# A change to a kernel

A Trainium2 kernel in Tile. Each change is traced through the code before it is run; then its result is given, and at the end why.

## The inputs

From the reference program:

~~~python
D_MODEL = 1024
BATCH = 1
SEQ = 128
DEPTH = 2
DEC_BATCH = 1
DEC_SEQ = 512
PAST_LEN = 256
GRID_W = 64
N_MIXERS = 2
N_NA_LAYERS = (DEPTH + 1) // 2
N_SSM_LAYERS = DEPTH // 2
NA_HEADS = 16
HEAD_DIM = D_MODEL // NA_HEADS
ATTN_SCALE = HEAD_DIM ** -0.5
WIN_R = 8
WIN_C = 16
Q_BLOCK_C = 16
KEY_BLOCK_C = 2 * WIN_C
ATTN_Q_BLOCK = 128
SSM_GROUP = 16
SSM_GROUPS = D_MODEL // SSM_GROUP
SSM_STATE = 64
N_DIR = 2
D_FF = -(-8 * D_MODEL // (3 * 256)) * 256
N_MOD = 6
EPS = 1e-6
kernel_name = "hybrid_natten_s5_diffusion_step"
~~~

The reference program's inputs, by name, type and shape:

~~~text
x_prompt: float32 [1, 128, 1024]
x_sample: float32 [1, 512, 1024]
cache_k: float32 [1, 1, 256, 16, 64]
cache_v: float32 [1, 1, 256, 16, 64]
state_ssm_re: float32 [1, 1, 2, 64, 64]
state_ssm_im: float32 [1, 1, 2, 64, 64]
c: float32 [1, 1024]
c_ctx: float32 [1024]
norm_mix: float32 [2, 1024]
norm_ffn: float32 [2, 1024]
ada_w: float32 [2, 1024, 6144]
ada_b: float32 [2, 6144]
na_w_qkv: float32 [1, 1024, 3072]
na_w_o: float32 [1, 1024, 1024]
na_q_gain: float32 [1, 64]
na_k_gain: float32 [1, 64]
na_rpb: float32 [1, 16, 15, 31]
ssm_lambda_re: float32 [1, 2, 64, 64]
ssm_lambda_im: float32 [1, 2, 64, 64]
ssm_log_step: float32 [1, 2, 64]
ssm_b_re: float32 [1, 2, 64, 64, 16]
ssm_b_im: float32 [1, 2, 64, 64, 16]
ssm_c_re: float32 [1, 2, 64, 16, 64]
ssm_c_im: float32 [1, 2, 64, 16, 64]
ssm_d: float32 [1, 1024]
ssm_w_glu: float32 [1, 1024, 2048]
ffn_w1: float32 [2, 1024, 2816]
ffn_w3: float32 [2, 1024, 2816]
ffn_w2: float32 [2, 2816, 1024]
~~~

## The kernel

This version passes the check below. Parts that the changes do not touch are left out, as marked.

~~~python
# ... lines 1 to 3 stand in the diff
import concourse.bass as bass
import concourse.tile as tile
from concourse import mybir
from concourse.masks import make_identity
F32 = mybir.dt.float32
F32R = mybir.dt.float32r
BF16 = mybir.dt.bfloat16
F16 = mybir.dt.float16
I32 = mybir.dt.int32
# ... lines 13 to 15 left out
PSUM = bass.MemoryType.PSUM
DRAM = bass.MemoryType.DRAM
P = 128
D = 1024
KT = D // P
NTOK = 640
HALF = 320
NCTX = 128
HEADS = 16
HD = 64
NPAIR = HEADS // 2
# ... lines 27 to 31 left out
GROUPS = 64
GC = 16
TC = 8
GT = P // GC
NST = 64
NCOL = 81
WROW = 82
NPW = 9
LC = 16
# ... lines 41 to 50 left out
BW = 2 * 648 + 16
NP = 96
SH, SC, GA = 0, 1, 2
# ... lines 54 to 56 left out
JOB = 40
def tail_order(n, tail=4):
    r = [(m, h) for m in range(n - tail) for h in range(2)]
    return r + [(m, h) for h in range(2) for m in range(n - tail, n)]
def head_order(n, head=2):
    return [(m, h) for h in range(2) for m in range(head)] + [(m, h) for m in range(head, n) for h in range(2)]
def psplit(ap):
    v = ap.rearrange("p (t j) -> p t j", j=LC + LL)
    return ((0, v[:, :, 0:LC]), (1, v[:, :, LC:]))
class Kernel:
    def __init__(self, tc, a, o, dbg=None, stop=None):
        self.tc, self.nc, self.a, self.o, self.dbg, self.stop = tc, tc.nc, a, o, dbg or {}, stop
    def load_w(self, src, nk):
        nc = self.nc
        raw = self.wraw.tile([P, KT, P], F32, tag="wraw", name="wraw")
        nc.sync.dma_start(raw[:, :nk, :], src)
        pool, tag = self.wsets[self.wi % len(self.wsets)]
        self.wi += 1
        wh = pool.tile([P, KT, P], F32R, tag="wh" + tag, name="wh")
        wl = pool.tile([P, KT, P], F32R, tag="wl" + tag, name="wl")
        nc.scalar.activation(wh[:, :nk, :], raw[:, :nk, :], AF.Copy)
        nc.vector.tensor_tensor(wl[:, :nk, :], raw[:, :nk, :], wh[:, :nk, :], op=ALU.subtract)
        return wh, wl
    def wpool(self, es, name, raw, sets):
        self.wraw = es.enter_context(self.tc.tile_pool(name=name + "r", bufs=raw, side="right", reuse_waits="tile"))
        p = es.enter_context(self.tc.tile_pool(name=name, bufs=1, side="right", reuse_waits="tile"))
        self.wsets = [(p, f"{name}{i}") for i in range(sets)]
        self.wi = 0
    def htiles(self, raw=False):
        tiles = [[self.hp.tile([P, 4 * 648], F32R, tag=tag, name=tag) for _ in range(2)] for tag in ("hh", "hl")]
        parts = [[t[k // 4][:, (k % 4) * 648 : (k % 4) * 648 + NTOK] for k in range(KT)] for t in tiles]
        return (parts, tiles) if raw else parts
    def btiles(self, n):
        parts = []
        for _ in range(2):
# ... lines 92 to 104 stand in the diff
        nc.scalar.activation(r0, ms, AF.Abs_reciprocal_sqrt, bias=self.eps, scale=1.0 / dim)
        t = pool.tile([P, n], F32, tag="rs_b", name="rs_b", bufs=1)
        nc.scalar.activation(t, r0, AF.Square)
        nc.vector.scalar_tensor_tensor(t, ms, dim * EPS, t, op0=ALU.add, op1=ALU.mult)
        nc.vector.tensor_scalar(t, t, -0.5 / dim, 1.5, op0=ALU.mult, op1=ALU.add)
        if mult is None:
            nc.vector.tensor_tensor(r0, t, r0, op=ALU.mult)
        else:
            nc.vector.scalar_tensor_tensor(r0, t, mult, r0, op0=ALU.mult, op1=ALU.mult)
        return r0
    def ada(self, layer, which, fts):
        nc = self.nc
        for ft in fts:
            raw = self.adap.tile([P, D], F32, tag="adaw", name="adaw")
            nc.sync.dma_start(raw, self.a["ada"][layer, which * KT + ft])
            for cond in range(2):
                junk = self.adap.tile([P, D], BF16, tag="adaj", name="adaj", bufs=1)
                nc.vector.scalar_tensor_tensor(
                    junk, raw, 1.0, self.cs[:, cond, :], op0=ALU.mult, op1=ALU.mult,
                    accum_out=self.macc[:, layer, which, ft, cond : cond + 1],
                )
            b = self.adab[:, layer, which, ft : ft + 1]
            dst = self.mod[:, layer, which, ft, :]
            src = self.macc[:, layer, which, ft, :]
            if which in (1, 4):
                gn = self.normg[:, layer, which // 3, ft : ft + 1]
                nc.vector.tensor_scalar(dst, src, b, 1.0, op0=ALU.add, op1=ALU.add)
                nc.vector.tensor_scalar(dst, dst, gn, None, op0=ALU.mult)
            else:
                nc.vector.tensor_scalar(dst, src, b, None, op0=ALU.add)
    def modcol(self, layer, which, ft, cond):
        return self.mod[:, layer, which, ft, cond : cond + 1]
# ... lines 137 to 141 left out
            s = self.npool.tile([P, HALF], F32, tag="xr", name="sq", bufs=4)
# ... lines 143 to 146 left out
        t = self.npool.tile([P, HALF], F32, tag="xr", name="xr", bufs=4)
        nc.vector.tensor_tensor(t, x, rs, op=ALU.mult)
        for c, ti in segs(t):
# ... lines 150 to 154 left out
    def split(self, hi, lo, x):
        self.nc.scalar.activation(hi, x, AF.Copy)
        self.nc.vector.tensor_tensor(lo, x, hi, op=ALU.subtract)
    def norm_ms(self, acc):
        ms = self.aux.tile([P, HALF], F32, tag="aux", name="ms")
        self.nc.tensor.matmul(ms, self.ones, acc, start=True, stop=True)
        return ms
    def norm_split(self, half, ms, xsrc, hh, hl, layer, sub, segs):
        c0 = half * HALF
        rs = self.rstd(self.npool, ms, HALF, float(D))
        for k in range(KT):
            h = self.modulate(xsrc(k, c0), rs, layer, sub, k, segs)
            self.split(hh[k][:, c0 : c0 + HALF], hl[k][:, c0 : c0 + HALF], h)
# ... lines 168 to 170 left out
        for (c, xi), (_, pi) in zip(psplit(xs), psplit(ps)):
# ... lines 172 to 177 left out
    def run(self):
        tc, nc, a = self.tc, self.nc, self.a
        with ExitStack() as es:
            pool = lambda name, bufs=1, **kw: es.enter_context(tc.tile_pool(name=name, bufs=bufs, **kw))
            cp = pool("const")
            self.dp = pool("dp", space=DRAM)
# ... lines 184 to 192 left out
            x0 = self.xp.tile([P, KT, NTOK], F32, tag="x", name="x0")
            self.cs = cp.tile([P, 2, D], F32, name="cs")
            self.adab = cp.tile([P, 2, 6, KT], F32, name="adab")
            nc.sync.dma_start(self.adab, a["ada_b"])
            self.normg = cp.tile([P, 2, 2, KT], F32, name="normg")
            nc.sync.dma_start(self.normg, a["norms"])
            self.macc = cp.tile([P, 2, 6, KT, 2], F32, name="macc")
# ... lines 200 to 217 stand in the diff
                self.ffn(0)
# ... lines 219 to 231 stand in the diff
                self.bg = iter(())
                self.ffn(1)
    def attention_layer(self, x0):
# ... lines 235 to 242 stand in the diff
            self.gain = self.ap.tile([P, P], F32, name="gain", bufs=1)
            self.gcol = self.ap.tile([P, 2], F32, name="gcol", bufs=1)
            self.mhalf = self.ap.tile([P, 8], F32, name="mhalf", bufs=1)
            nc.gpsimd.memset(self.mhalf, -0.5)
            self.h = self.htiles()
            jobs = [("qk", 0), ("v", 0), ("qk", 1)]
            for c in range(1, NPAIR // 2):
                jobs += [("qk", 2 * c), ("v", c), ("qk", 2 * c + 1)]
            self.jobs = iter(jobs)
# ... lines 252 to 272 stand in the diff
                        at += 1
                    if 0 <= i + 1 < n:
                        self.weigh(st[i + 1])
                    while at < to:
                        next(fill, None)
                        at += 1
                    if 0 <= i < n:
                        self.values(st[i], st.get(i - 1))
                    if i >= 0 and i % 10 in (1, 4, 7):
                        w = next(ada, None)
                        if w:
                            with tc.issue_after(self.mark.ins):
                                self.ada(0, w[0], (w[1],))
# ... lines 286 to 293 stand in the diff
        ct = self.ap.tile([P, KT, 2], F32, name="condt", bufs=1)
        nc.sync.dma_start(ct, a["cond_t"])
        cr = self.ap.tile([1, 2 * D], F32, tag="vp", name="condr", bufs=3)
        nc.sync.dma_start(cr, a["cond"])
        for k in range(0, KT, 2):
            nc.sync.dma_start(x0[:, k : k + 2, :], a["x_old"][:, k : k + 2, :])
        nc.sync.dma_start(self.gain, a["kgain"].broadcast_to([P, P]))
# ... lines 301 to 303 left out
        for i in range(4):
            ps = self.psT.tile([P, 512], F32, tag="pt", name="csps")
            nc.tensor.matmul(ps, self.ones[0:1, :], cr[:, i * 512 : (i + 1) * 512], start=True, stop=True)
            nc.scalar.activation(self.cs.rearrange("p c d -> p (c d)")[:, i * 512 : (i + 1) * 512], ps, AF.Silu)
        ms = [self.psS.tile([P, 512], F32, tag="s", name="ms") for _ in range(2)]
        for k in range(KT):
            sq = self.ap.tile([P, 2, NTOK], F32, tag="qkl", name="sq0")[:, 0, :]
            nc.scalar.activation(sq, x0[:, k, :], AF.Square)
            for i in range(2):
                nc.tensor.matmul(ms[i][:, :HALF], self.ones, sq[:, i * HALF : (i + 1) * HALF], start=(k == 0), stop=(k == KT - 1))
        self.ada(0, SC, range(2))
        sh = [self.mm.tile([P, 512], F32, tag="mm", name="shps") for _ in range(2)]
        for k in range(KT):
            raw = self.ap.tile([P, D], F32, tag="vp", name="adas", bufs=3)
            nc.sync.dma_start(raw, a["ada_sh"][k])
            for i in range(2):
                nc.tensor.matmul(sh[i][:2, :], ct[:, k, :], raw[:, i * 512 : (i + 1) * 512], start=(k == 0), stop=(k == KT - 1))
# ... lines 321 to 323 left out
        for i in range(2):
            nc.scalar.activation(row[:, i, :], sh[i][:2, :], AF.Copy)
        for k in range(KT):
            nc.tensor.transpose(tp[:, 2 * k : 2 * k + 2], row[:, k // 4, (k % 4) * P : (k % 4 + 1) * P], self.ident[:2, :2])
        nc.vector.tensor_tensor(
            self.mod[:, 0, SH], tp[:, : 2 * KT].rearrange("p (k c) -> p k c", c=2),
            self.adab[:, 0, SH].unsqueeze(2).broadcast_to([P, KT, 2]), op=ALU.add,
        )
        rs = self.ap.tile([P, 2, NTOK], F32, tag="qkh", name="rs0")
        r, t = rs[:, 0, :], rs[:, 1, :]
        for i in range(2):
            c = slice(i * HALF, (i + 1) * HALF)
            nc.scalar.activation(r[:, c], ms[i][:, :HALF], AF.Abs_reciprocal_sqrt, bias=self.eps, scale=1.0 / D)
            nc.scalar.activation(t[:, c], r[:, c], AF.Square)
            nc.vector.scalar_tensor_tensor(t[:, c], ms[i][:, :HALF], D * EPS, t[:, c], op0=ALU.add, op1=ALU.mult)
            nc.vector.tensor_scalar(t[:, c], t[:, c], -0.5 / D, 1.5, op0=ALU.mult, op1=ALU.add)
            nc.vector.tensor_tensor(r[:, c], t[:, c], r[:, c], op=ALU.mult)
        for k in range(KT):
# ... lines 342 to 349 stand in the diff
            for c, cols in ((0, slice(0, NCTX)), (1, slice(NCTX, NTOK))):
                nc.vector.tensor_scalar(
                    x0[:, k, cols], x0[:, k, cols], self.modcol(0, SC, k, c), self.modcol(0, SH, k, c), op0=ALU.mult, op1=ALU.add
                )
            self.split(h[0][k], h[1][k], x0[:, k, :])
            for t in range(5):
                self.token_matmuls(ps[t][:, :256], t, w, k)
        self.fetch()
        n = [self.qk_norm(ps[t][:, :256], 1) for t in range(2)]
        for t in range(5):
            self.qk_store(n.pop(0), t, 1, 0)
            if t < 3:
                n.append(self.qk_norm(ps[t + 2][:, :256], 1))
    def fetch(self):
        job = next(self.jobs, None)
        if job is None:
            return
        src = self.a["w_qk" if job[0] == "qk" else "w_v"][job[1]]
        w = [self.load_w(src[i], KT) for i in range(2)]
        v = lambda ap: ap.rearrange("p a b -> p (a b)").rearrange("p (k n) -> p k n", n=256)
        self.jw.append((job, [[v(w[i][part]) for i in range(2)] for part in range(2)]))
# ... lines 371 to 376 left out
    def projections(self, n):
        late = []
        for _ in range(n):
            self.fetch()
            (kind, i), w = self.jw.pop(0)
            if kind == "qk":
                self.jqk[i] = [self.ap.tile([P, 2, NTOK], F32R, tag=tag, name=tag) for tag in ("qkh", "qkl")]
            else:
                for pr in range(2):
                    self.jv[2 * i + pr] = self.ap.tile([P, 3, 10, P], BF16, tag="vp", name="vp", bufs=3)
            for t0, n in ((0, 2), (2, 2), (4, 1)):
                ps = self.mm.tile([P, 512], F32, tag="mm", name="qkps")
                for t in range(t0, t0 + n):
                    for k in range(KT):
                        self.token_matmuls(ps[:, (t - t0) * 256 : (t - t0 + 1) * 256], t, w, k)
                        yield
                    if late:
                        self.qk_store(*late.pop())
                if kind == "qk":
                    late.append((self.qk_norm(ps[:, : n * 256], n), t0, n, i))
                else:
                    self.v_split(i, ps[:, : n * 256].rearrange("p (t h d) -> p t h d", h=2, d=P), t0, n)
            if kind == "v":
                for pr in range(2):
                    self.v_rest(2 * i + pr)
        for _ in range(8):
            yield
        self.qk_store(*late.pop())
# ... lines 405 to 416 left out
        nc.vector.tensor_tensor(v(y), v(ps), ss.unsqueeze(2).broadcast_to([P, g, HD]), op=ALU.mult)
        return y
    def qk_store(self, y, t0, n, hp):
# ... lines 420 to 428 left out
        for i in range(2):
            hi, lo = (d[:, i, t0 * P : (t0 + n) * P] for d in self.jqk[hp])
            src, g = tq[:, i * n * P : (i + 1) * n * P], self.gcol[:, i : i + 1]
# ... lines 432 to 437 left out
        nc.vector.tensor_tensor(rr, src, dst(0), op=ALU.subtract)
        nc.scalar.activation(dst(1), rr, AF.Copy)
        nc.vector.tensor_tensor(dst(2), rr, dst(1), op=ALU.subtract)
# ... lines 441 to 456 left out
    def scores(self, hp, b, j):
# ... lines 458 to 501 left out
    def values(self, u, before):
# ... lines 503 to 512 left out
        for t, v in enumerate(vt):
# ... lines 514 to 519 left out
        nc.scalar.activation(u["otok"][:, j * HD : (j + 1) * HD], o, AF.Copy, scale=u["sm"][:, 2:3])
    def turn(self, u, ot):
# ... lines 522 to 524 left out
        if b < 0:
            dst = ot[:, hp, :].rearrange("p (t j) -> p t j", t=TC)[:, :, 0:LC]
            src = pt.rearrange("p (j t) -> p t j", t=TC)
            nc.scalar.activation(dst, src, AF.Copy)
        else:
            for g in range(2):
# ... lines 531 to 570 stand in the diff
            g = self.htiles()
            w = {}
            for f, half in head_order(nf, 2 if ci == 0 else 0):
# ... lines 574 to 599 stand in the diff
                        self.sumsq_add(self.acc[half], x[:, m, c0 : c0 + HALF], m == 0)
                    else:
# ... lines 602 to 610 stand in the diff
        e.tensor_tensor(outr, outr, tmp, op=ALU.subtract)
        e.tensor_tensor(outi, ar, bi, op=ALU.mult)
        e.tensor_tensor(tmp, ai, br, op=ALU.mult)
        e.tensor_tensor(outi, outi, tmp, op=ALU.add)
    def trig_arg(self, out, th, t):
        e = self.nc.vector
        e.tensor_scalar(t, th, INV2PI, MAGIC, op0=ALU.mult, op1=ALU.add)
        e.tensor_scalar(t, t, -MAGIC, None, op0=ALU.add)
        for i, c in enumerate((PI_A, PI_B, PI_C)):
            e.scalar_tensor_tensor(out, t, -c, out if i else th, op0=ALU.mult, op1=ALU.add)
        e.tensor_scalar(out, out, PI32, -PI32, op0=ALU.min, op1=ALU.max)
    def exp(self, out, x, t, r, i):
        e = self.nc.vector
        e.tensor_scalar(x, x, 88.0, -87.0, op0=ALU.min, op1=ALU.max)
        e.tensor_scalar(t, x, 1.0 / math.log(2.0), MAGIC, op0=ALU.mult, op1=ALU.add)
        e.tensor_scalar(t, t, -MAGIC, None, op0=ALU.add)
        for n, c in enumerate((LN2_A, LN2_B)):
            e.scalar_tensor_tensor(r, t, -c, r if n else x, op0=ALU.mult, op1=ALU.add)
        e.tensor_scalar(t, t, 127.0, float(1 << 23), op0=ALU.add, op1=ALU.mult)
# ... lines 630 to 644 left out
        e.tensor_scalar(u, mag, float(TC), None, op0=ALU.mult)
# ... lines 646 to 648 left out
        e.tensor_scalar(th, th, float(TC), None, op0=ALU.mult)
# ... lines 650 to 654 left out
        nc.scalar.activation(are, t, AF.Sin, bias=self.halfpi, scale=-1.0)
        nc.scalar.activation(c8, u, AF.Sin, bias=self.halfpi, scale=-1.0)
# ... lines 657 to 672 left out
    def ssm_prep(self):
        nc, a = self.nc, self.a
        sp, e = self.sp, nc.vector
        G, L = GROUPS, 2 * NST
        are, aim, fre, fim, _, c8, s8 = (self.lt[:, i] for i in range(7))
# ... lines 678 to 681 left out
        for k in range(TC):
            ps = self.aux.tile([P, 512], F32, tag="aux", name="zT")
# ... lines 684 to 720 left out
        for ct in range(KT):
# ... lines 722 to 735 left out
    def rotations(self, g0, c8, s8):
        nc, sp = self.nc, self.sp
# ... lines 738 to 744 left out
        while n < LL:
            tmp = sp.tile([P, GT, 32], F32, tag="etmp", name="etmp")[:, :, :n]
            br, bi = (en[:, i, :, n : n + 1].broadcast_to([P, GT, n]) for i in range(2))
# ... lines 748 to 751 left out
    def store_rotations(self, ct, et):
        nc = self.nc
        g0 = ct * GT
# ... lines 755 to 763 left out
    def input_matrices(self, ct, h, qd):
        nc, a, sp = self.nc, self.a, self.sp
# ... lines 766 to 773 left out
    def chunk_outputs(self, ct, h, pt, fe):
        nc, a, sp, e = self.nc, self.a, self.sp, self.nc.vector
# ... lines 776 to 782 left out
        br, bi = (cb[:, 0, i].unsqueeze(2).broadcast_to(full) for i in range(2))
# ... lines 784 to 798 left out
    def chunk_response(self, ct, h, c, dcol):
        nc, sp, e = self.nc, self.sp, self.nc.vector
# ... lines 801 to 803 left out
        dm = sp.tile([48, n, GC], F32, tag="dm", name="dm")
        e.tensor_tensor(
            dm[32:48], self.ident[32:48, 32:48].unsqueeze(1).broadcast_to([GC, n, GC]),
            dcol[32:48, gs : gs + n].unsqueeze(2).broadcast_to([GC, n, GC]), op=ALU.mult,
        )
        td = self.dp.tile([GC, n, (2 * TC - 1) * GC], F32, tag="td", name="td", bufs=2)
        kk = sp.tile([48, n, NPW * GC], F32, tag="o", name="kk")
        for j in range(0, n, 2):
            ps = self.aux.tile([P, 512], F32, tag="aux", name="kkps")
            for g in range(j, j + 2):
                for i in range(2):
                    nc.tensor.matmul(
                        ps[:48, (g - j) * 144 : (g - j + 1) * 144], bb[:, i, g].rearrange("p k c -> p (k c)"),
                        co[:, i, g].rearrange("p k c -> p (k c)"), start=(i == 0), stop=(i == 1),
                    )
            nc.scalar.activation(kk[:, j : j + 2].rearrange("p g n -> p (g n)"), ps[:48, :288], AF.Copy)
        both = kk[32:48, :, 128:144]
        e.tensor_tensor(both, both, dm[32:48], op=ALU.add)
        nc.sync.dma_start(td[:, :, 0 : 7 * GC], kk[16:32, :, GC : 8 * GC])
        nc.sync.dma_start(td[:, :, 7 * GC : 8 * GC], both)
        nc.sync.dma_start(td[:, :, 8 * GC :], kk[0:16, :, 0 : 7 * GC])
# ... lines 825 to 860 stand in the diff
            s0 = rp.tile([P, 2, GROUPS], F32, name="s0")
            nc.sync.dma_start(s0, a["ssm_s0"])
            fin = rp.tile([P, 2, GROUPS], F32, name="fin")
            dmask = rp.tile([P, WROW], F32, name="dmask")
# ... lines 865 to 879 stand in the diff
                nc.sync.dma_start(bt, self.bd[ct])
                et = mp.tile([P, 2, NX], F32, tag="et", name="et", bufs=2)
                nc.sync.dma_start(et, self.ed[ct].rearrange("p i g c -> p i (g c)"))
                cm = mp.tile([P, 2, 2, GT // 2, P], F32, tag="cm", name="cm")
# ... lines 884 to 907 stand in the diff
                vs = []
                for i in range(2):
                    nc.scalar.activation(w[i][:NST, LC + 1 : NW : WROW], s0[:NST, i, g0 : g0 + GT], AF.Copy)
                    nc.scalar.activation(w[i][NST:, WROW : NW + 1 : WROW], s0[NST:, i, g0 : g0 + GT], AF.Copy)
                    v = mp.tile([P, NW + 1], F32, tag=f"v{i}", name="v")
                    nc.vector.tensor_tensor_scan(v[:NST, 1:], dc[:NST, :NW], w[i][:NST, :NW], 0.0, op0=ALU.mult, op1=ALU.add)
                    nc.vector.tensor_tensor_scan(v[NST:, NW - 1 :: -1], dc[NST:, NW:0:-1], w[i][NST:, NW:0:-1], 0.0, op0=ALU.mult, op1=ALU.add)
                    nc.scalar.activation(fin[:NST, i, g0 : g0 + GT], v[:NST, LC + 1 : NW : WROW], AF.Copy)
# ... lines 916 to 932 stand in the diff
                zv = zg.rearrange("p (b g) t j -> p b g t j", b=2)[:, :, :, ct % 2, :]
                nc.scalar.activation(zv[:, :, :, :LC], yv[:, :, :, :LC], AF.Gelu_apprx_tanh)
                nc.scalar.activation(zv[:, :, :, LC:], yv[:, :, :, LC + 1 : NCOL], AF.Gelu_apprx_tanh)
                if ct % 2:
                    zc = mp.tile([P, TC, 2, LC + LL], F32, tag="zc", name="zc")
                    for t in range(TC):
                        nc.sync.dma_start(zc[:, t].rearrange("p k j -> p (k j)"), zg[t * GC : (t + 1) * GC].rearrange("p g k j -> p g (k j)"))
# ... lines 940 to 972 stand in the diff
def perm_layer0():
    s = np.arange(512).reshape(8, 8, 8).transpose(1, 0, 2).reshape(-1)
    return np.concatenate([np.arange(128), 128 + s])
def perm_layer1():
    p = np.arange(128).reshape(LC, TC)
    s = 128 + np.arange(512).reshape(LL, TC)
    return np.concatenate([p, s], 0).T.reshape(-1)
def bias_index():
    idx = np.full((3, 2, 8, 8, 4, 8, 8), 15 * 31, np.int64)
    for kind, blk in enumerate((0, 1, 3)):
# ... lines 983 to 988 left out
        dc = np.clip(kcol - qcol, -15, 15)
        idx[kind] = np.where(ok, (kr - r + 7) * 31 + dc + 15, 15 * 31)
# ... lines 991 to 993 left out
def layout(i):
    fp, p0, p1 = perm_features(), perm_layer0(), perm_layer1()
    x = np.concatenate([i["x_prompt"][0], i["x_sample"][0]], 0)[:, fp]
    r = {}
    xt = lambda p: np.ascontiguousarray(x[p].T.reshape(KT, P, NTOK).transpose(1, 0, 2))
# ... lines 999 to 1012 left out
    r["w_o"] = wtiles(i["na_w_o"][0][:, fp], KT, KT)
# ... lines 1014 to 1023 left out
    r["w_glu"] = wtiles(i["ssm_w_glu"][0][fp].reshape(D, 2, D)[:, :, fp].reshape(D, 2 * D), KT, 2 * KT)
# ... lines 1025 to 1064 left out
~~~

## The check

Each version is built for the chip and then run in the instruction-level simulator with its race detector on. The run must end, and the outputs must be finite and agree with the reference within bounds. A version can fail by a data race, a semaphore race, a deadlock, NaN or inf, wrong values, a read of memory that it has not written, or a refusal by the build. The simulator fills memory that was never written with NaN and refuses most reads of bytes that still belong to an earlier tile. Tile gives a tile its slot at its first write; tiles of one tag take their slots in the order in which the code first writes them, while other ready work may be reordered; a deadlock over slots is found when the kernel is built. The race detector takes semaphore waits and drains, with what follows from them, as order. Queue order serves between TensorE's matmuls and transposes, except in the row-tile case below; on another engine it does not order a compute instruction's write after an earlier compute instruction's read, whatever the distance. It also counts as data races, when nothing orders them, two engines on one PSUM bank and 32-partition quadrant, reads included; two matmuls from different row tiles of one tiling mode into one bank and quadrant; and two Pool instructions in which different Q7 cores both read or both write the same 16 partitions, the cores being counted from each operand's start partition. A wait on an engine's compute instruction covers its earlier compute instructions. Most reads of SBUF or PSUM bytes last written under another tensor's name are refused, padding included.

## Change 1, to the kernel above

~~~diff
--- before.py
+++ after.py
@@ -1,3 +1,4 @@
+import itertools
 import math
 from contextlib import ExitStack
 import numpy as np
@@ -92,13 +93,16 @@
             t = [self.bp.tile([P, BW], F32R, tag="b", name="bt") for _ in range((n + 1) // 2)]
             parts.append([t[k // 2][:, (k % 2) * 648 : (k % 2) * 648 + NTOK] for k in range(n)])
         return parts
-    def linear(self, ps, w, h, nk, c0, n):
-        nc = self.nc
-        i = 0
-        for k in range(nk):
-            for x, y in ((0, 0), (0, 1), (1, 0)):
-                nc.tensor.matmul(ps, w[x][:, k, :], h[y][k][:, c0 : c0 + n], start=(i == 0), stop=(i == 3 * nk - 1))
-                i += 1
+    def linear(self, ps, w, h, nk, c0, ks=None):
+        for k in range(nk) if ks is None else ks:
+            for i, (x, y) in enumerate(((0, 0), (0, 1), (1, 0))):
+                self.nc.tensor.matmul(
+                    ps, w[x][:, k, :], h[y][k][:, c0 : c0 + HALF],
+                    start=(k == 0 and i == 0), stop=(k == nk - 1 and i == 2),
+                )
+    def bank(self, name):
+        self.bi = (self.bi + 1) % len(self.banks)
+        return self.banks[self.bi].tile([P, HALF], F32, tag="mm", name=name)
     def rstd(self, pool, ms, n, dim, mult=None):
         nc = self.nc
         r0 = pool.tile([P, n], F32, tag="rs_a", name="rs_a", bufs=1)
@@ -200,18 +204,21 @@
             self.mod = cp.tile([P, 2, 6, KT, 2], F32, name="mod")
             self.lt = cp.tile([P, 7, GROUPS], F32, name="lt")
             self.e16 = cp.tile([P, 2, GROUPS], F32, name="e16")
+            self.bi = 0
             with ExitStack() as l0:
-                self.adap = l0.enter_context(tc.tile_pool(name="adap", bufs=2, side="right"))
+                right = lambda name, bufs, l=l0: l.enter_context(tc.tile_pool(name=name, bufs=bufs, side="right", reuse_waits="tile"))
+                psum = lambda name, bufs: l0.enter_context(tc.tile_pool(name=name, bufs=bufs, space=PSUM))
                 self.wpool(l0, "w0", 2, 4)
-                ot = self.attention_layer(x0)
-            with ExitStack() as l0:
-                self.adap = l0.enter_context(tc.tile_pool(name="adapf", bufs=1, side="right", reuse_waits="tile"))
-                self.wpool(l0, "wf", 2, 4)
+                self.mm = psum("mm", 2)
+                with ExitStack() as l1:
+                    self.adap = right("adap", 2, l1)
+                    self.attention_layer(x0)
+                self.adap = right("adapf", 1)
                 self.accp, self.bp = pool("accp", 2, reuse_waits="tile"), pool("bp", 8, reuse_waits="tile")
-                self.npool = l0.enter_context(tc.tile_pool(name="npool", bufs=2, side="right", reuse_waits="tile"))
-                self.sp = l0.enter_context(tc.tile_pool(name="sp", bufs=1, side="right", reuse_waits="tile"))
-                with tc.tile_pool(name="mmo", bufs=7, space=PSUM) as self.mm:
-                    self.attention_out(ot)
+                self.npool, self.sp = right("npool", 2), right("sp", 1)
+                self.banks = [psum("mmf", 4)] * 4 + [self.mm] * 2
+                self.aux = psum("auxf", 2)
+                self.attention_out()
                 if self.stop == "attn":
                     return
                 self.bg = self.ssm_prep()
@@ -219,13 +226,18 @@
             self.dump("x2", self.x)
             if self.stop == "ffn0":
                 return
-            z = self.ssm_layer()
             with ExitStack() as l1:
-                self.adap = l1.enter_context(tc.tile_pool(name="adap1", bufs=2))
-                self.npool = l1.enter_context(tc.tile_pool(name="npool1", bufs=2))
-                self.wpool(l1, "w1", 3, 5)
-                with tc.tile_pool(name="mmg", bufs=7, space=PSUM) as self.mm:
-                    self.glu(z)
+                right = lambda name, bufs: l1.enter_context(tc.tile_pool(name=name, bufs=bufs, side="right", reuse_waits="tile"))
+                self.wraw = right("w1r", 3)
+                self.ssm_layer()
+                self.adap, self.npool = right("adap1", 2), right("npool1", 2)
+                p = right("w1", 1)
+                self.wsets = [(p, f"w1{i}") for i in range(6)]
+                self.wi = 0
+                psum = lambda name, bufs: l1.enter_context(tc.tile_pool(name=name, bufs=bufs, space=PSUM))
+                self.banks = [psum("mmg", 6)] * 6
+                self.aux = psum("auxg", 2)
+                self.glu()
                 self.dump("x3", self.x)
                 if self.stop == "ssm":
                     return
@@ -235,8 +247,7 @@
         tc, nc, a = self.tc, self.nc, self.a
         with ExitStack() as es:
             pool = lambda name, bufs=1, **kw: es.enter_context(tc.tile_pool(name=name, bufs=bufs, **kw))
-            self.mm = pool("mm", 3, space=PSUM)
-            self.psS = pool("psS", 2, space=PSUM)
+            self.psS = pool("psS", 3, space=PSUM)
             self.psT = pool("psT", 2, space=PSUM)
             self.aux = pool("aux", 1, space=PSUM)
             self.ap = pool("ap", 2)
@@ -252,21 +263,26 @@
             self.jw, self.jqk, self.jv = [], {}, {}
             self.start(x0)
             ot = self.xp.tile([P, NPAIR, NTOK], F32, tag="x", name="ot")
-            fill = self.projections(len(jobs) - 1)
+            fill = itertools.chain(self.projections(len(jobs) - 1), self.out_start(ot))
             ada = iter([(wh, ft) for ft in range(KT) for wh in (GA, 4, 3)])
             units = [(hp, b, j) for hp in range(NPAIR) for b in range(-1, 4) for j in range(2)]
             n = len(units)
             goal = [0]
             for i in range(n):
-                goal.append(goal[-1] + (5 if i // 10 % 2 == 0 else 7))
+                goal.append(goal[-1] + ((5, 7)[i // 10 % 2] if i < n - 10 else 2))
             at, st = -JOB, {}
+            self.out, ready = None, []
             with tc.manual_schedule(engines={nc.tensor.engine}):
-                for i in range(-2, n + 1):
-                    to = -JOB // 2 * (i == -2) if i < 0 else goal[min(i + 1, len(goal) - 1)]
-                    if i + 2 < n:
-                        st[i + 2] = self.scores(*units[i + 2])
+                for i in range(-3, n + 1):
+                    to = (-24, -12, 0)[i + 3] if i < 0 else goal[min(i + 1, len(goal) - 1)]
+                    if i + 3 < n:
+                        st[i + 3] = self.scores(*units[i + 3])
                     if i > 0 and units[i - 1][2]:
                         self.turn(st[i - 1], ot)
+                        if i % 10 == 0:
+                            ready.append(i // 10 - 1)
+                    if self.out and ready:
+                        self.out_split(ot, ready)
                     half = at + (to - at) // 2
                     while at < half:
                         next(fill, None)
@@ -286,8 +302,10 @@
                     if i == 1:
                         with tc.high_priority(offset=-4000):
                             self.ssm_lambda(self.ap)
+                for _ in fill:
+                    pass
+                self.out_split(ot, ready)
             self.dump("ot", ot)
-            return ot
     def start(self, x0):
         nc, a = self.nc, self.a
         h = self.h
@@ -342,8 +360,8 @@
             nc.vector.tensor_tensor(x0[:, k, :], x0[:, k, :], r, op=ALU.mult)
         (kind, i), w = self.jw.pop(0)
         self.jqk[0] = [self.ap.tile([P, 2, NTOK], F32R, tag=tag, name=tag) for tag in ("qkh", "qkl")]
-        ps = [self.mm.tile([P, 512], F32, tag="mm", name="qkps") for _ in range(3)]
-        ps += [self.psS.tile([P, 512], F32, tag="s", name="qkps") for _ in range(2)]
+        ps = [self.mm.tile([P, 512], F32, tag="mm", name="qkps") for _ in range(2)]
+        ps += [self.psS.tile([P, 512], F32, tag="s", name="qkps") for _ in range(3)]
         for k in range(KT):
             if k > 1:
                 self.ada(0, SC, (k,))
@@ -531,40 +549,51 @@
                 dst = ot[:, hp, :].rearrange("p (c j) -> p c j", c=TC)[:, :, LC:].rearrange("p c (r g) -> p c r g", g=8)[:, :, :, 2 * b + g]
                 src = pt[:, g * 64 : (g + 1) * 64].rearrange("p (r c) -> p c r", c=8)
                 nc.scalar.activation(dst, src, AF.Copy)
-    def attention_out(self, ot):
-        nc, a = self.nc, self.a
-        o = self.htiles()
-        for k in range(KT):
-            self.split(o[0][k], o[1][k], ot[:, k, :])
+    def out_split(self, ot, pairs):
+        while pairs:
+            k = pairs.pop(0)
+            self.split(self.out[0][k], self.out[1][k], ot[:, k, :])
+    def out_start(self, ot):
+        self.out = self.htiles()
+        self.ow = {0: self.load_w(self.a["w_o"][0], KT)}
+        yield
+        self.ops = {}
+        for half in range(2):
+            self.ops[half] = self.mm.tile([P, HALF], F32, tag="mm", name="mmps")
+            for k in range(KT - 1):
+                self.linear(self.ops[half], self.ow[0], self.out, KT, half * HALF, (k,))
+                yield
+    def attention_out(self):
+        nc, a, o = self.nc, self.a, self.out
         x = self.xp.tile([P, KT, NTOK], F32, tag="x", name="x1")
         self.x = x
         for k in range(0, KT, 2):
             nc.sync.dma_start(x[:, k : k + 2, :], a["x_new"][:, k : k + 2, :])
         self.acc = [self.accp.tile([P, HALF], F32, tag="acc", name="acc") for _ in range(2)]
-        w = {}
+        self.fh = self.btiles(KT)
+        w = self.ow
         for m, half in tail_order(KT):
+            c0 = half * HALF
             if m not in w:
                 w[m] = self.load_w(a["w_o"][m], KT)
-            c0 = half * HALF
-            ps = self.mm.tile([P, HALF], F32, tag="mm", name="mmps")
-            self.linear(ps, w[m], o, KT, c0, HALF)
+            if m == 0:
+                ps = self.ops[half]
+                self.linear(ps, w[m], o, KT, c0, (KT - 1,))
+            else:
+                ps = self.bank("mmps")
+                self.linear(ps, w[m], o, KT, c0)
             self.residual(x, m, c0, ps, GA, 0)
             self.sumsq_add(self.acc[half], x[:, m, c0 : c0 + HALF], m == 0)
+            if m == KT - 1:
+                self.ffn_norm(0, half)
         self.dump("x1", x)
+    def ffn_norm(self, layer, half):
+        self.norm_split(half, self.norm_ms(self.acc[half]), lambda k, c: self.x[:, k, c : c + HALF], *self.fh, layer, 1, psplit)
     def ffn(self, layer):
-        tc = self.tc
-        with tc.tile_pool(name="mmf", bufs=6, space=PSUM) as self.mm, \
-                tc.tile_pool(name="auxf", bufs=2, space=PSUM) as self.aux:
-            self.ffn_body(layer)
-    def ffn_body(self, layer):
-        nc, a, x = self.nc, self.a, self.x
-        h = self.btiles(KT)
-        acc, self.acc = self.acc, [self.accp.tile([P, HALF], F32, tag="acc", name="acc") for _ in range(2 * (1 - layer))]
-        for half in range(2):
-            ms = self.norm_ms(acc[half])
-            self.norm_split(half, ms, lambda k, c: x[:, k, c : c + HALF], h[0], h[1], layer, 1, psplit)
+        nc, a, x, h = self.nc, self.a, self.x, self.fh
+        self.acc = [self.accp.tile([P, HALF], F32, tag="acc", name="acc") for _ in range(2 * (1 - layer))]
         self.ada(layer, 5, range(KT))
-        todo = [(1, wh, ft) for wh in (SC, SH) for ft in range(KT)] if layer == 0 else []
+        todo = [(wh, ft) for wh in (SC, SH, GA, 4) for ft in range(KT)] if layer == 0 else []
         f0 = 0
         for ci, nf in enumerate(FF_CHUNKS):
             last = ci == len(FF_CHUNKS) - 1
@@ -574,26 +603,25 @@
                 if f not in w:
                     w[f] = [self.load_w(a[f"w{i}_{layer}"][f0 + f], KT) for i in (1, 3)]
                 c0 = half * HALF
-                p1 = self.mm.tile([P, HALF], F32, tag="mm", name="p1")
-                p3 = self.mm.tile([P, HALF], F32, tag="mm", name="p3")
-                self.linear(p1, w[f][0], h, KT, c0, HALF)
-                self.linear(p3, w[f][1], h, KT, c0, HALF)
+                p1 = self.bank("p1")
+                p3 = self.bank("p3")
+                self.linear(p1, w[f][0], h, KT, c0)
+                self.linear(p3, w[f][1], h, KT, c0)
                 s = self.npool.tile([P, HALF], F32, tag="xr", name="silu", bufs=4)
                 nc.scalar.activation(s, p1, AF.Silu)
                 nc.vector.tensor_tensor(s, s, p3, op=ALU.mult)
                 self.split(g[0][f][:, c0 : c0 + HALF], g[1][f][:, c0 : c0 + HALF], s)
                 next(self.bg, None)
-                if half:
-                    for l, wh, ft in todo[:1]:
-                        self.ada(l, wh, (ft,))
-                    todo = todo[1:]
+                if half and todo:
+                    wh, ft = todo.pop(0)
+                    self.ada(1, wh, (ft,))
             w = {}
             for m, half in tail_order(KT, 4 if last else 0):
                 if m not in w:
                     w[m] = self.load_w(a[f"w2_{layer}"][m, :, f0 : f0 + nf, :], nf)
                 c0 = half * HALF
-                ps = self.mm.tile([P, HALF], F32, tag="mm", name="p2")
-                self.linear(ps, w[m], g, nf, c0, HALF)
+                ps = self.bank("p2")
+                self.linear(ps, w[m], g, nf, c0)
                 self.residual(x, m, c0, ps, 5, layer)
                 if last:
                     if layer == 0:
@@ -602,9 +630,15 @@
                         nc.sync.dma_start(self.o["y"][:, m, c0 : c0 + HALF], x[:, m, c0 : c0 + HALF])
                 if half:
                     next(self.bg, None)
+                    if todo and m % 2:
+                        wh, ft = todo.pop(0)
+                        self.ada(1, wh, (ft,))
+                if last and layer == 0 and m == KT - 1:
+                    self.ssm_input(half)
             f0 += nf
-        for _ in self.bg:
-            pass
+            if ci == 1:
+                for _ in self.bg:
+                    pass
     def cmul(self, e, outr, outi, ar, ai, br, bi, tmp, neg=False):
         e.tensor_tensor(outr, ar, br, op=ALU.mult)
         e.tensor_tensor(tmp, ai, bi, op=ALU.mult)
@@ -825,36 +859,37 @@
         lags = (2 * TC - 1) * GC
         win = bass.AP(tensor=td.tensor, offset=td.offset + (TC - 1) * GC, ap=[[lags, GC * n], [-GC, TC], [1, P]])
         nc.sync.dma_start(self.md[ct, h].rearrange("(t c) g j -> (c g) t j", c=GC), win)
+    def ssm_input(self, half):
+        nc, x = self.nc, self.x
+        if half == 0:
+            self.ut = [[self.bp.tile([P, BW], F32, tag="b", name=name) for _ in range(KT // 2)] for name in ("u", "uu")]
+            self.u = [t[:, : 2 * 648].rearrange("p (t k j) -> p t k j", t=TC, k=2) for t in self.ut[0]]
+            for i in range(KT // 2):
+                nc.gpsimd.memset(self.u[i][:, :, :, LC], 0.0)
+                nc.gpsimd.memset(self.ut[1][i][:, 2 * 648 :], 0.0)
+        u = self.u
+        c0 = half * HALF
+        rs = self.rstd(self.npool, self.norm_ms(self.acc[half]), HALF, float(D))
+        for k in range(KT):
+            t = self.npool.tile([P, HALF], F32, tag="xr", name="xr", bufs=4)
+            nc.vector.tensor_tensor(t, x[:, k, c0 : c0 + HALF], rs, op=ALU.mult)
+            dst = u[k // 2][:, 4 * half : 4 * half + 4, k % 2, :]
+            for (c, ti), di in zip(psplit(t), (dst[:, :, :LC], dst[:, :, LC + 1 :])):
+                nc.scalar.activation(di, ti, AF.Identity, bias=self.modcol(1, SH, k, c), scale=self.modcol(1, SC, k, c))
+            if k % 2:
+                for t in range(4 * half, 4 * half + 4):
+                    dst = self.ut[1][k // 2][t * GC : (t + 1) * GC, : 2 * 648].rearrange("p (g n) -> p g n", g=GT)
+                    nc.sync.dma_start(dst, u[k // 2][:, t].rearrange("p k j -> p (k j)"))
     def ssm_layer(self):
-        tc, nc, a, x = self.tc, self.nc, self.a, self.x
+        tc, nc, a = self.tc, self.nc, self.a
         NW = GT * WROW
         NX = GT * NCOL
+        uu = lambda g, ct: self.ut[1][ct // 2][:, (g * 2 + ct % 2) * NCOL : (g * 2 + ct % 2) * NCOL + NP]
+        u = self.u
         with ExitStack() as es:
             pool = lambda name, bufs=1, **kw: es.enter_context(tc.tile_pool(name=name, bufs=bufs, **kw))
             mp, rp = pool("mp"), pool("rp")
-            self.npool = pool("npools", 2)
             psa = pool("psa", 1, space=PSUM)
-            self.aux = pool("auxs", 1, space=PSUM)
-            tiles = [[self.bp.tile([P, BW], F32, tag="b", name=name) for _ in range(KT // 2)] for name in ("u", "uu")]
-            u = [t[:, : 2 * 648].rearrange("p (t k j) -> p t k j", t=TC, k=2) for t in tiles[0]]
-            uu = lambda g, ct: tiles[1][ct // 2][:, (g * 2 + ct % 2) * NCOL : (g * 2 + ct % 2) * NCOL + NP]
-            for i in range(KT // 2):
-                nc.gpsimd.memset(u[i][:, :, :, LC], 0.0)
-                nc.gpsimd.memset(tiles[1][i][:, 2 * 648 :], 0.0)
-            for half in range(2):
-                c0 = half * HALF
-                ms = self.norm_ms(self.acc[half])
-                rs = self.rstd(self.npool, ms, HALF, float(D))
-                for k in range(KT):
-                    t = self.npool.tile([P, HALF], F32, tag="xr", name="xr", bufs=1)
-                    nc.vector.tensor_tensor(t, x[:, k, c0 : c0 + HALF], rs, op=ALU.mult)
-                    dst = u[k // 2][:, 4 * half : 4 * half + 4, k % 2, :]
-                    for (c, ti), di in zip(psplit(t), (dst[:, :, :LC], dst[:, :, LC + 1 :])):
-                        nc.vector.tensor_scalar(di, ti, self.modcol(1, SC, k, c), self.modcol(1, SH, k, c), op0=ALU.mult, op1=ALU.add)
-                    if k % 2:
-                        for t in range(4 * half, 4 * half + 4):
-                            dst = tiles[1][k // 2][t * GC : (t + 1) * GC, : 2 * 648].rearrange("p (g n) -> p g n", g=GT)
-                            nc.sync.dma_start(dst, u[k // 2][:, t].rearrange("p k j -> p (k j)"))
             if "u" in self.dbg:
                 for k in range(KT):
                     nc.sync.dma_start(self.dbg["u"][:, k].rearrange("p (t j) -> p t j", t=TC), u[k // 2][:, :, k % 2, :])
@@ -865,15 +900,15 @@
             nc.gpsimd.memset(dmask, 1.0)
             nc.gpsimd.memset(dmask[:, 0:1], 0.0)
             nc.gpsimd.memset(dmask[:, LC + 1 : LC + 2], 0.0)
-            wt = [[rp.tile([P, NW + 1], F32, name=f"w{i}{j}") for j in range(2)] for i in range(2)]
-            xt = [rp.tile([P, NX + 16], F32, name=f"x{i}") for i in range(2)]
-            for i in range(2):
-                nc.gpsimd.memset(xt[i][:, NX:], 0.0)
-                for j in range(2):
-                    nc.gpsimd.memset(wt[i][j], 0.0)
+            w = [rp.tile([P, NW + 1], F32, name=f"w{i}") for i in range(2)]
+            xt = [[rp.tile([P, NX + 16], F32, name=f"x{i}{j}") for j in range(2)] for i in range(2)]
             dc = rp.tile([P, NW + 1], F32, name="dec")
             nc.gpsimd.memset(dc[:, NW:], 0.0)
-            z, zt = self.htiles(True)
+            for i in range(2):
+                nc.gpsimd.memset(w[i], 0.0)
+                for j in range(2):
+                    nc.gpsimd.memset(xt[i][j][:, NX:], 0.0)
+            self.z, zt = self.htiles(True)
             for ct in range(KT):
                 g0 = ct * GT
                 bt = mp.tile([P, 2, GT, 2 * NST], F32, tag="bt", name="bt", bufs=2)
@@ -884,24 +919,21 @@
                 nc.sync.dma_start(cm.rearrange("p h i g j -> p h (i g j)"), self.cd[ct].rearrange("h p i g j -> p h (i g j)"))
                 mt = mp.tile([P, GT, P], F32, tag="mt", name="mt")
                 nc.sync.dma_start(mt.rearrange("p (h g) j -> p h g j", h=2), self.md[ct].rearrange("h p g j -> p h g j"))
-                nc.gpsimd.tensor_tensor(
-                    dc[:, :NW].rearrange("p (g c) -> p g c", g=GT), self.lt[:, 4, g0 : g0 + GT].unsqueeze(2).broadcast_to([P, GT, WROW]),
-                    dmask.unsqueeze(1).broadcast_to([P, GT, WROW]), op=ALU.mult,
-                )
+                for g in range(GT):
+                    nc.scalar.activation(dc[:, g * WROW : (g + 1) * WROW], dmask, AF.Copy, scale=self.lt[:, 4, g0 + g : g0 + g + 1])
                 ps = []
                 for i in range(2):
                     s = psa.tile([P, 2, 512], F32, tag=f"s{i}", name="sps")
                     for g in range(GT):
                         nc.tensor.matmul(s[:, g // 4, (g % 4) * NP : (g % 4 + 1) * NP], bt[:, i, g], uu(g, ct), start=True, stop=True)
                     ps.append(s[:, :, : 4 * NP].rearrange("p b (g c) -> p b g c", c=NP)[:, :, :, :NCOL])
-                w = wt[ct % 2]
                 v4 = lambda ap: ap.rearrange("p (b g c) -> p b g c", b=2, c=NCOL)
                 g3 = lambda ap: ap.rearrange("p (g c) -> p g c", g=GT)
                 w3 = [g3(w[i][:, :NW])[:, :, 1:] for i in range(2)]
                 cs, sn = et[:, 0, :], et[:, 1, :]
                 for i in range(2):
-                    t1 = mp.tile([P, NX], F32, tag="t1", name="t1", bufs=2)
-                    t2 = mp.tile([P, NX], F32, tag="t2", name="t2", bufs=2)
+                    t1 = mp.tile([P, NX], F32, tag="t1", name="t1")
+                    t2 = mp.tile([P, NX], F32, tag="t2", name="t2")
                     nc.vector.tensor_tensor(v4(t1), ps[i], v4(cs), op=ALU.mult)
                     nc.vector.tensor_tensor(v4(t2), ps[1 - i], v4(sn), op=ALU.mult)
                     nc.vector.tensor_tensor(w3[i], g3(t1), g3(t2), op=(ALU.subtract if i else ALU.add))
@@ -916,17 +948,19 @@
                     nc.scalar.activation(fin[NST:, i, g0 : g0 + GT], v[NST:, 0:NW:WROW], AF.Copy)
                     vs.append(g3(v[:, :NW])[:, :, 1:])
                 for i in range(2):
-                    t1 = mp.tile([P, NX], F32, tag="t1", name="t1", bufs=2)
-                    xo = xt[i][:, :NX]
-                    nc.vector.tensor_tensor(g3(xo), vs[i], g3(cs), op=ALU.mult)
-                    nc.vector.tensor_tensor(g3(t1), vs[1 - i], g3(sn), op=ALU.mult)
-                    nc.vector.scalar_tensor_tensor(xo, xo, 1.0 if i == 0 else -1.0, t1, op0=ALU.mult, op1=ALU.subtract)
+                    for j, e in enumerate((cs, sn)):
+                        nc.vector.scalar_tensor_tensor(
+                            g3(xt[i][j][:, :NX]), vs[i ^ j], -1.0 if i or j else 1.0, g3(e), op0=ALU.mult, op1=ALU.mult
+                        )
                 y = psa.tile([P, 2, 512], F32, tag="y", name="y")
                 for g in range(GT):
                     yo = y[:, g // 4, (g % 4) * NP : (g % 4 + 1) * NP]
                     nc.tensor.matmul(yo, mt[:, g], uu(g, ct), start=True, stop=False)
                     for i in range(2):
-                        nc.tensor.matmul(yo, cm[:, g // 4, i, g % 4], xt[i][:, g * NCOL : g * NCOL + NP], start=False, stop=(i == 1))
+                        for j in range(2):
+                            nc.tensor.matmul(
+                                yo, cm[:, g // 4, i, g % 4], xt[i][j][:, g * NCOL : g * NCOL + NP], start=False, stop=(i == 1 and j == 1)
+                            )
                 if ct % 2 == 0:
                     zg = mp.tile([P, GT, 2, LC + LL], F32, tag="zg", name="zg")
                 yv = y[:, :, : 4 * NP].rearrange("p b (g c) -> p b g c", c=NP)
@@ -940,33 +974,47 @@
                     k = ct - 1
                     v = lambda t: t[k // 4][:, (k % 4) * 648 : (k % 4 + 2) * 648].rearrange("p (k n) -> p k n", k=2)[:, :, :NTOK].rearrange("p k (t j) -> p t k j", t=TC)
                     self.split(v(zt[0]), v(zt[1]), zc)
-            fo = mp.tile([P, 2, GROUPS], F32, tag="t1", name="fo", bufs=2)
-            ft = mp.tile([P, GROUPS], F32, tag="t2", name="ft", bufs=2)
+            fo = mp.tile([P, 2, GROUPS], F32, tag="t1", name="fo")
+            ft = mp.tile([P, GROUPS], F32, tag="t2", name="ft")
             self.cmul(nc.gpsimd, fo[:, 0], fo[:, 1], fin[:, 0], fin[:, 1], self.e16[:, 0], self.e16[:, 1], ft)
             nc.sync.dma_start(self.o["st_re"], fo[:, 0])
             nc.sync.dma_start(self.o["st_im"], fo[:, 1])
-        return z
-    def glu(self, z):
-        nc, a, x = self.nc, self.a, self.x
+            self.gw = {0: [self.load_b(a["w_glu"][i * KT]) for i in (0, 1)]}
+    def load_b(self, src):
+        nc = self.nc
+        raw = self.wraw.tile([P, KT, P], F32, tag="wraw", name="wraw")
+        nc.sync.dma_start(raw, src)
+        w = [self.bp.tile([P, BW], F32R, tag="b", name="bw")[:, : KT * P].rearrange("p (k n) -> p k n", n=P) for _ in range(2)]
+        self.split(w[0], w[1], raw)
+        return w
+    def glu(self):
+        nc, a, x, z, w = self.nc, self.a, self.x, self.z, self.gw
         self.acc = [self.accp.tile([P, HALF], F32, tag="acc", name="acc") for _ in range(2)]
-        self.ada(1, GA, range(KT))
-        w = {}
-        for m, half in tail_order(KT, 2):
+        todo = list(range(KT))
+        early = {}
+        for half in range(2):
+            early[half] = [self.bank(n) for n in ("pg", "pv")]
+            for i in range(2):
+                self.linear(early[half][i], w[0][1 - i], z, KT, half * HALF, range(KT - 2))
+        for m, half in tail_order(KT, 3):
             if m not in w:
                 w[m] = [self.load_w(a["w_glu"][i * KT + m], KT) for i in range(2)]
             c0 = half * HALF
-            pv = self.mm.tile([P, HALF], F32, tag="mm", name="pv")
-            pg = self.mm.tile([P, HALF], F32, tag="mm", name="pg")
-            self.linear(pg, w[m][1], z, KT, c0, HALF)
-            self.linear(pv, w[m][0], z, KT, c0, HALF)
+            pg, pv = early[half] if m == 0 else [self.bank(n) for n in ("pg", "pv")]
+            ks = range(KT - 2, KT) if m == 0 else None
+            self.linear(pg, w[m][1], z, KT, c0, ks)
+            self.linear(pv, w[m][0], z, KT, c0, ks)
             s = self.npool.tile([P, HALF], F32, tag="xr", name="sig", bufs=4)
             nc.scalar.activation(s, pg, AF.Sigmoid)
             nc.vector.tensor_tensor(s, s, pv, op=ALU.mult)
             self.residual(x, m, c0, s, GA, 1)
             self.sumsq_add(self.acc[half], x[:, m, c0 : c0 + HALF], m == 0)
-            if half:
-                self.ada(1, 4, (m,))
+            if half == 0:
                 self.ada(1, 3, (m,))
+            if m == KT - 2 and half == 0:
+                self.fh = self.btiles(KT)
+            if m == KT - 1:
+                self.ffn_norm(1, half)
 def perm_features():
     p = np.arange(D).reshape(KT, GT, GC)
     return np.ascontiguousarray(p.transpose(0, 2, 1)).reshape(-1)
~~~

### Trace

1. The hunks in order.
 - `itertools` is imported.
 - `linear` gains `ks`, and its start/stop flags now go by k. `bank` rotates over PSUM pools.
 - `run`: pool `mm` (2 banks) outlives attention. `mmf` 4 and `auxf` 2 follow; later `mmg` 6 and `auxg` 2.
 - `attention_layer`: `psS` goes from 2 to 3, lookahead from 2 to 3, `goal` changes, and `fill` is chained with `out_start`. `out_split` writes `self.out`.
 - `start`: 2 `mm` banks plus 3 `psS` banks.
 - `attention_out`: w_o tile 0 is partly done in advance, and `ffn_norm` is called inside.
 - `ffn`: banks, a longer ada list, and `ssm_input` at the end.
 - `ssm_layer`: the norm moves out, one `w` pair, four `xt`, and y takes 5 matmuls per group.
 - `glu`: `load_b` weights from pool `bp`, and early partial sums.

2. PSUM banks. Attention: mm 2 + psS 3 + psT 2 + aux 1 = 8. After it: mm 2 + mmf 4 + auxf 2 = 8. SSM: three tiles of [P, 2, 512] fp32, 2 banks each, make 6, and `aux` is no longer used there. GLU: 6 + 2 = 8. All fit the 8 banks.

3. Flags in `linear`. Does splitting a group over time break accumulation? Start is set only at k = 0, i = 0, and stop at k = nk-1, i = 2. The Trainium skill's PSUM page says that a first-matmul flag clears bits for the whole bank on the quadrants that the matmul writes, so another group starting in the same bank and quadrant would damage an open one. Each open group here has its own bank-padded tile: `ops[0]` and `ops[1]` take the two `mm` slots, and the GLU `early` sums take 4 of 6 slots. No start falls inside an open bank.

4. The scores moved one unit earlier. Does `scores(*units[i + 3])` come before its q/k stores? `jobs` has 3 + 3*3 = 12 entries, and `projections(11)` runs v0, qk1, qk2, v1, qk3, qk4, v2, qk5, qk6, v3, qk7, at 5 * 8 = 40 yields each. Calls of `next(fill)` number at + 40.
 - First trip: qk1 uses calls 41 to 80. Its t0 = 0 store is issued in call 65 and its t0 = 2 store in call 81. Unit 10 is scored at i = 7, after 40 + 35 = 75 calls, and unit 12 at i = 9, after 85.
 - Middle: qk3 uses calls 161 to 200, with stores in 185 and 201. Unit 30 at i = 27 has 195 calls before it, and unit 32 at i = 29 has 205.
 - Last: qk7 uses calls 401 to 440, with stores in 425 and 441. Unit 70 at i = 67 has 435 and unit 72 at i = 69 has 445.
 The permutation `transpose(1, 0, 2)` puts 64 tokens in each group of 8 columns. A 32-column key block for b = 0 should therefore stay in tokens 128 to 383, but the body of `scores` is left out. On the printed numbers the first two stores of a pair are in time.

5. `out_start` against `out_split`. Is each pair split before the matmul that reads it is issued? The generator has 11 * 40 = 440 yields, then `for _ in range(8): yield`, making 448. Call 449 runs the last `qk_store`, ends `projections`, enters `out_start`, executes `self.out = self.htiles()` and `load_w`, and stops at its bare `yield`. Call 450 makes `ops[0]` and issues `self.linear(self.ops[half], self.ow[0], self.out, KT, half * HALF, (k,))` with half 0, k = 0.

6. When do calls 449 and 450 fall? For i = -3, -2, -1 the targets -24, -12, 0 use 16 + 12 + 12 = 40 calls. `goal` adds 5, 7, 5, 7, 5, 7, 5 per unit for pairs 0 to 6, so goal[70] = 10 * 41 = 410, and i = 69 still satisfies `i < n - 10`. goal[69] = 405. In trip i = 69 `to` is goal[70] = 410, so calls 446 to 450 happen there: half = 405 + 2 = 407 gives 446 and 447, then `weigh`, then 448, 449 and 450. The first `w_o` matmul is therefore issued in trip i = 69.

7. Has anything written `self.out` by then? The only writer is `out_split`, reached through `if self.out and ready:`. That test stands above both fill loops. At the top of trip 69 `self.out` is still None, because call 449 comes later in that trip. Pairs 0 to 5 wait in `ready`, and pair 6 joins at i = 70. The first `self.split(self.out[0][k], self.out[1][k], ot[:, k, :])` is thus issued in trip 70, after the matmuls of call 450.

8. Could some reordering save it? Tensor instructions sit in `manual_schedule` in written order, and dependencies are drawn from the accesses already traced. A read traced before any write gets no dependency on that later write; the later write is instead ordered behind the read. The three matmuls read `self.out[0][0]` and `self.out[1][0]`, columns 0 to 319, with no producer. These tiles carry tags `hh` and `hl`, the same as the earlier `self.h`. The `hp` pool line is left out, so the bytes are either never written or still `self.h`'s. Both are refused reads; for unwritten bytes the simulator's fill is NaN.

9. Is the count off by one anywhere? If call 450 fell in trip 70, all would be well: pairs 0 to 6 are split at its top, and k = 0..6 follow. The margin is exactly one call. `at` starts at -JOB with JOB = 40, and every `next(fill, None)` is paired with `at += 1`; `start` takes no `fill`. The body of `projections` is printed through its final `late.pop()`. The count stands.

10. The remaining places. `bp` has 8 slots. `fh` takes 8, then u/uu 8 after the last w1/w3 read, then two `bw` and 8 more `fh` at m = 6, after m = 0 has consumed `bw`. Requests follow frees.
 `xt` algebra: x0 = v0·cs - v1·sn uses signs +1 and -1. For i = 1 the old -(v1·cs) - v0·sn is matched by `vs[1]` with cs and `vs[0]` with sn, both at -1.
 In `ssm_layer`, `dc` is written by ScalarE from `dmask` with a [P, 1] scale, a legal operand. Column NW and the `xt` tails are memset.
 In `glu`, `ada(1, GA)` is gone, but `todo` in `ffn(0)` now lists GA and 4. The number of pops depends on `FF_CHUNKS`, which is left out.
 The SBUF total cannot be formed.

11. Weighing. The one certain fault is the k = 0 output-projection matmul issued one fill call before the split that fills its operand. It depends on Python trace order, so every schedule has it, and it comes before all the later layers. The expected failure is a read of unwritten or stale tile bytes. A build complaint about the same read is a lesser possibility, since the builder's treatment of a read before the first write is not printed.

Verdict before the run: it reads memory that it has not written, or goes out of bounds (chance of passing: 6 in 100).

### Result

The version read memory that it had not written, or went out of bounds.

~~~text
RuntimeError: Attempt to read data for sbuf tensor hh_5835 (id: 723) accessed memory that's potentially conflicting with
  - hh_115 (line 87, 
~~~

## Trying a fix

Steps 5 to 7 found this fault. hh_5835 is then the `self.out[0]` tile read in call 450, and hh_115 is the earlier `self.h` tile, made at line 87 in `htiles`, whose bytes still fill the slot. The message is cut after that line number.

~~~diff
--- before.py
+++ after.py
@@ -558,4 +558,5 @@
         self.ow = {0: self.load_w(self.a["w_o"][0], KT)}
         yield
+        yield
         self.ops = {}
         for half in range(2):
~~~

Call 450 becomes a bare yield, so the first w_o matmul is call 451 in trip 70, below `out_split`, which by then has pairs 0 to 6. The chain now ends after 464 yields, within the 470 calls reached in trip 79, and pair 7 is read only in `attention_out`. The patch adds no storage. The main risk is a second fault in the later layers, which the first one hid. Chance of passing: 72 in 100.

The patched version passed the check.

The pass confirms that the `hh` read was the fault and that no later one was hidden, in the simulator; the patched version was not run on a chip. The yield cures it: the split is traced first. It gives up one call of lead. The order still rests on a count, since call 451 is the first of trip 70. That `hh_115` is `self.h` is likely, not shown: among the printed calls of `htiles`, only the one for `self.h` is traced before `self.out`, and the `hp` line is left out.

## Why change 1 failed

A dependency is drawn from accesses already traced, so a read must be traced after the write that fills it. That rule is how Tile tracks dependencies, by each tile's access history as the instructions are traced. The message shows only the refused read, and the pass of the patched version agrees with the rule. Before the change `attention_out` split all of `ot` ahead of its first `linear`. By the code a chip would be harmed (not run): the three k = 0 matmuls of half 0 would sum old bytes, and the split that comes later cannot mend that.

The trace in hindsight. The verdict was right. Steps 5 to 7 decided it, and the one-call margin of step 9 holds on a recount. One count elsewhere is false: step 10 gives `bp` two `bw` tiles, but `load_b` makes two and is called for `i in (0, 1)`, so there are four. The verdict does not rest on it.

The result bears on the doubt in step 8, "either never written or still `self.h`'s": the message names an earlier `hh` tile. It also shows that the build let the read through, which step 11 had left open. Step 4 rests in part on the left-out body of `scores`, and step 10 leaves the pops open on the left-out `FF_CHUNKS`. The pass of the patched version leaves those places standing in the simulator.

To carry over. When a generator that is advanced by a call budget begins to read tiles that the outer loop fills, count the calls to its first read and compare that trip with the first trip in which the writer's condition holds. If both fall in one trip, the order of the lines inside it decides.
